# A change to a kernel

A Trainium2 kernel in raw Bass. Each change is traced through the code before it is run; then its result is given, and at the end why.

## The inputs

From the reference program:

~~~python
D_MODEL = 1024
BATCH = 1
SEQ = 128
DEPTH = 1
DEC_BATCH = 1
DEC_SEQ = 512
PAST_LEN = 128
GRID_W = 64
DN_HEADS = 4
DN_DK = 128
DN_DV = 128
DN_WIDTH = DN_HEADS * DN_DV
DN_CHUNK = 64
SHORT_CONV = 3
HY_WIDTH = D_MODEL // 2
HY_SHORT = 3
HY_EMB = 33
HY_FFN = 64
HY_TARGET = 1e-2
HY_FAST_DECAY = 0.3
HY_SLOW_DECAY = 1.5
N_EXPERTS = 16
EC_FACTOR = 2
EXPERT_FF = D_MODEL
N_MOD = 6
ALPHA = (2 * DEPTH) ** 0.25
BETA = (8 * DEPTH) ** -0.25
LN_EPS = 1e-5
RMS_EPS = 1e-6
QKV_WIDTH = 2 * DN_HEADS * DN_DK + DN_WIDTH
IN_SPLITS = (QKV_WIDTH, DN_WIDTH, 2 * DN_HEADS, 2 * DN_HEADS, 3 * HY_WIDTH, 2 * D_MODEL)
N_IN = QKV_WIDTH + DN_WIDTH + 4 * DN_HEADS + 3 * HY_WIDTH + 2 * D_MODEL
kernel_name = 'hybrid_deltanet_hyena_ec_diffusion_step'
~~~

The reference program's inputs, by name, type and shape:

~~~text
x_prompt: float32 [1, 128, 1024]
x_sample: float32 [1, 512, 1024]
state_delta_fwd: float32 [1, 1, 4, 128, 128]
state_delta_bwd: float32 [1, 1, 4, 128, 128]
c: float32 [1, 1024]
c_ctx: float32 [1024]
w_mod: float32 [1, 1024, 6144]
b_mod: float32 [1, 6144]
w_in: float32 [1, 1024, 5648]
conv_a_w: float32 [1, 3, 1536]
a_log: float32 [1, 2, 4]
dt_bias: float32 [1, 2, 4]
gnorm_w: float32 [1, 128]
conv_b_w: float32 [1, 3, 1536]
conv_b_b: float32 [1, 1536]
hy_w1: float32 [1, 33, 64]
hy_b1: float32 [1, 64]
hy_w2: float32 [1, 64, 64]
hy_b2: float32 [1, 64]
hy_w3: float32 [1, 64, 512]
hy_freq: float32 [1, 64]
hy_bias: float32 [1, 512]
w_up_a: float32 [1, 512, 1024]
w_up_b: float32 [1, 512, 1024]
w_out: float32 [1, 1024, 1024]
ln1_g: float32 [1, 1024]
ln1_b: float32 [1, 1024]
w_router: float32 [1, 1024, 16]
w_e_gate: float32 [1, 16, 1024, 1024]
w_e_up: float32 [1, 16, 1024, 1024]
w_e_down: float32 [1, 16, 1024, 1024]
ln2_g: float32 [1, 1024]
ln2_b: float32 [1, 1024]
~~~

## The kernel

This version passes the check below. Parts that the changes do not touch are left out, as marked.

~~~python
from contextlib import ExitStack
import math
import numpy as np
import concourse.bass as bass
from concourse import mybir
F32 = mybir.dt.float32
U32 = mybir.dt.uint32
ALU = mybir.AluOpType
ACT = mybir.ActivationFunctionType
AX = mybir.AxisListType.X
P = 128
D = 1024
KB = D // P
SEQ_S, SEQ_C = 512, 128
TOK = SEQ_S + SEQ_C
NT = TOK // P
ST = SEQ_S // P
HEADS = 4
E = 16
CAP_S, CAP_C = 2 * SEQ_S // E, 2 * SEQ_C // E
ALPHA = 2.0 ** 0.25
HYW = 512
HY_EMB = 33
FREQ_S, FREQ_C = 3 * SEQ_S // 4, 3 * SEQ_C // 4
FT = FREQ_S // P
# ... lines 26 to 31 left out
for _name, _n in (("cond", KB * 2), ("b_mod", 48), ("conv_a", 36), ("conv_b", 36), ("conv_bb", 12), ("skip", 4),
                  ("gnorm", 1), ("a_log", 8), ("dt_bias", 8), ("hy_b1", 1), ("hy_b2", 1), ("hy_freq", 1),
                  ("w_router", KB * 32), ("w_ba", KB * 32), ("hy_w1", 64), ("hy_w2", 64), ("hy_w3", HYW)):
    PK[_name] = (_at, _n)
    _at += _n
# ... lines 37 to 43 stand in the diff
CK_FIRST = CK["tri_f"][0]
CK_N = _at
FEATS_N = TOK + HYW
def filter_features(l):
    f = np.float32
    t = np.linspace(0.0, 1.0, l, dtype=f)[:, None]
    bands = (HY_EMB - 1) // 2
    w = (f(2.0 * math.pi) * np.arange(l, dtype=f) / f(l))[:, None].astype(f)
    ang = (w * np.linspace(1e-4, bands - 1, bands, dtype=f)[None, :]).astype(f)
    return np.concatenate([t, np.cos(ang), -np.sin(ang)], -1).astype(f).T
def constants():
    ck = np.zeros((P, CK_N), np.float32)
    def put(name, v):
        a, n = CK[name]
        ck[:, a:a + n] = np.asarray(v, np.float32).reshape(P, n)
# ... lines 59 to 62 left out
    put("tri_f", up)
    put("tri_b", up.T)
    put("neg_f", np.where(up, 0.0, -1e30))
    put("neg_b", np.where(up.T, 0.0, -1e30))
    lo = np.zeros((P, LEVELS, P))
    for lev in range(LEVELS):
        b = 1 << lev
        same = (i[:, None] // (2 * b)) == (i[None, :] // (2 * b))
        lo[:, lev] = same & ((i[:, None] % (2 * b)) >= b) & ((i[None, :] % (2 * b)) < b)
# ... lines 72 to 78 stand in the diff
    feats = np.zeros((P, FEATS_N), np.float32)
    feats[:HY_EMB, 0:SEQ_S] = filter_features(SEQ_S)
    feats[:HY_EMB, SEQ_S:TOK] = filter_features(SEQ_C)
    deltas = np.abs(np.linspace(math.log(1e-2) / 1.5, math.log(1e-2) / 0.3, HYW, dtype=np.float32))
    feats[:, TOK:] = deltas[None, :]
    def dft(l, nf):
        period = 2 * nf
        ang = 2 * np.pi * ((np.arange(nf) + 0.5)[None, :] * np.arange(l)[:, None] % period) / period
        fwd = np.stack([np.cos(ang), np.sin(ang)], 1)
# ... lines 88 to 112 left out
def build(nc, T, O):
    ctx = ExitStack()
    with ctx:
        def sb(name, cols):
            return ctx.enter_context(nc.sbuf_tensor(name, [P, cols], F32))
        sems = {}
        def sem(name):
            if name not in sems:
                sems[name] = ctx.enter_context(nc.semaphore(name))
            return sems[name]
        SLOT = KB * 512
        ring = sb("ring", 4 * SLOT)
# ... lines 125 to 128 left out
        modT = sb("modT", 96)
        misc = sb("misc", 2700)
        dec = sb("dec", 13 * 40)
        stats = sb("stats", NT * 12 + NT * 2 + NT + 24 + NT * 16)
        bank = [ctx.enter_context(nc.psum_tensor(f"bank{i}", [P, 512], F32)) for i in range(8)]
        def C(name):
            a, n = CK[name]
            return ck[:, a:a + n]
# ... lines 137 to 139 left out
        def reg(a, n):
            return front[:, a:a + n]
        ident, ones = C("ident"), C("ones")
        eps_ln, eps_q, eps_k = (C("eps")[:, i:i + 1] for i in range(3))
        bn = stats[:, 0:NT * 12].rearrange("p (t s) -> p t s", t=NT)
# ... lines 145 to 187 left out
        state = [reg(W0 + 9216 + 512 * r, 512).rearrange("p (h v) -> p h v", h=HEADS) for r in range(2)]
        zT, oG = R[0], R[1]
        sig = reg(W0, 5120).rearrange("p (b t) -> p b t", b=8)
        mixedT = reg(W0 + 5120, 5120).rearrange("p (b t) -> p b t", b=KB)
        uptmp = misc[:, 0:TOK]
        diag = ck[:, CK_FIRST:CK_FIRST + 2048].rearrange("p (c k f) -> p c k f", c=2, k=KB)
        grow = reg(5120, 2048).rearrange("p (c d) -> p c d", c=2)
        lnrow = reg(W0 + 2048, 2048).rearrange("p (j d) -> p j d", j=2)
# ... lines 196 to 232 stand in the diff
        def wslot(s, k=KB):
            return slot(s).rearrange("p (k n) -> p k n", k=k)
        slot_full = [sem(f"slot_full{i}") for i in range(6)]
        w_in = T["w_in"].rearrange("(k p) n -> p k n", p=P)
        w_mod = T["w_mod"].rearrange("(k p) n -> p k n", p=P)
        w_out = T["w_out"].rearrange("(k p) n -> p k n", p=P)
# ... lines 239 to 254 left out
        CH, last_use, fills = {}, [None] * 6, [0] * 6
        loads = []
        for name, s, src, used, value in chunks:
# ... lines 258 to 263 left out
        block = ctx.enter_context(nc.Block())
        @block.sync
        def _(sp):
            sp.dma_start(pk[:, :], T["packed"]).then_inc(sem("loaded"), 16)
            sp.dma_start(feats[0:HY_EMB, 0:TOK], T["const_feats"][0:HY_EMB, 0:TOK]).then_inc(sem("loaded"), 16)
            sp.dma_start(feats[:, TOK:], T["const_feats"][:, TOK:]).then_inc(sem("loaded"), 16)
            sp.dma_start(ck[:, 0:CK_FIRST], T["const_ck"][:, 0:CK_FIRST]).then_inc(sem("loaded"), 16)
            for n, (s, src, before) in enumerate(loads):
                if before:
                    sp.wait_ge(sem(before[0]), before[1])
                dst = slot(s)
                if src.shape[-1] != SLOT:
                    dst = wslot(s, src.shape[1])
                sp.dma_start(dst, src).then_inc(slot_full[s], 16)
                if n == 4:
                    sp.dma_start(h[:, 0:ST, :], T["x_sample"].rearrange("(t p) d -> p t d", p=P)).then_inc(sem("x_in"), 16)
                    sp.dma_start(h[:, ST, :], T["x_prompt"]).then_inc(sem("x_in"), 16)
                    sp.dma_start(posc, T["pos_col"]).then_inc(sem("x_in"), 16)
                    sp.dma_start(posr, T["pos_row"]).then_inc(sem("x_in"), 16)
                if n == 5:
# ... lines 284 to 296 stand in the diff
                        sp.wait_ge(sem("gu_mm"), e * 2 - (1 if s < 2 else 0))
# ... lines 298 to 314 stand in the diff
                for k in range(KB):
                    i = mm(bank[SPREAD_BANKS[which][2 * c + k // 4]][:, P * (k % 4):P * (k % 4) + P], ones,
                           diag[:, c, k, :])
                i.then_inc(sem("spread_mm"), 1)
        def delta_pe(pe, mm):
            tri = (C("tri_f"), C("tri_b"))
# ... lines 321 to 328 left out
            def tile(p, r, src, hh):
                return src[:, hh, P * TILE[r][p]:P * TILE[r][p] + P]
# ... lines 331 to 335 left out
            for p in range(NT):
# ... lines 337 to 340 left out
                for r in range(2):
                    pe.wait_ge(sem(f"dn_LT{r}"), 4 * (p + 1))
                    heads(r, 0, lambda hh, o: pe.transpose(o, dLnT[r][:, hh, :], ident)).then_inc(sem(f"dn_pe{r}"), 1)
                for lev in range(1, LEVELS):
                    for r in range(2):
# ... lines 346 to 350 left out
                        if lev == KT_LEVEL:
                            dve(r, "AT")
                            heads(r, 3, lambda hh, o: pe.transpose(o, tile(p, r, kT, hh), ident)).then_inc(sem(f"dn_pe{r}"), 1)
# ... lines 354 to 388 left out
        def _(pe):
            def mm(out, lhsT, rhs, k=0, n=1):
                return pe.matmul(out, lhsT, rhs, start=(k == 0), stop=(k == n - 1))
            def full(name):
                pe.wait_ge(slot_full[CH[name][0]], CH[name][1])
            def spectrum(table, src, read, per_output):
                for j in range(FT + 1):
# ... lines 396 to 398 left out
                    for out, cs in ((A, 0), (B, 1)):
                        if j < FT:
                            for t in range(ST):
                                at = 2 * FREQ_S * t + FREQ_S * cs + P * j
                                i = mm(out[:, :], table[:, at:at + P], src[:, t, :], t, ST)
                        else:
                            at = 2 * FREQ_S * ST + FREQ_C * cs
                            i = mm(out[0:FREQ_C, :], table[:, at:at + FREQ_C], src[:, ST, :])
                    i.then_inc(sem("spec_mm"), 1)
            def transpose_tokens(src, ready, read):
                for k in range(KB):
# ... lines 410 to 414 left out
                    pe.transpose(bank[k % 2][:, 0:P], src[:, ST, P * k:P * k + P], ident).then_inc(sem(ready), 1)
            pe.wait_ge(sem("loaded"), 64)
            for layer, (w, rows) in enumerate((("hy_w1", HY_EMB), ("hy_w2", 64))):
# ... lines 418 to 421 left out
                mm(bank[2 * layer + 1][0:64, 0:SEQ_C], K(w)[0:rows, :], rhs[0:rows, SEQ_S:TOK]).then_inc(sem("hid_mm"), 1)
# ... lines 423 to 504 left out
            def spread_head(n, v, A, B, spread):
                o = slice(32 * n, 32 * n + 32)
                mm(bank[A][:, :], C("first_row")[o, :], v[o, 0:SEQ_S])
                mm(bank[B][:, 0:SEQ_C], C("first_row")[o, :], v[o, SEQ_S:TOK]).then_inc(sem(spread), 1)
# ... lines 509 to 519 left out
            for cb in range(4):
# ... lines 521 to 525 left out
                for j in range(2):
                    at = 2 * FT * 512 + SEQ_C * j
# ... lines 528 to 569 left out
            pe.wait_ge(sem("dec"), 2)
# ... lines 571 to 574 left out
            pe.wait_ge(sem("dec"), DEC_G)
# ... lines 576 to 579 left out
            mm(bank[2][:, 64:104], ones, d_g).then_inc(sem("gc_mm"), 1)
# ... lines 581 to 585 left out
            pe.wait_ge(sem("dec"), DEC_ALL)
# ... lines 587 to 606 left out
            for half in range(2):
# ... lines 608 to 620 left out
                for b in range(4):
                    n = 4 * half + b
                    if b == 1:
                        pe.wait_ge(sem("zg"), 2 * (12 + 8 * half))
# ... lines 625 to 627 left out
                    for w, src, A, B in (("upa", oG, banks[0], banks[1]), ("upb", ybT, banks[2], banks[3])):
                        for k in range(4):
                            lw = wslot(CH[w][0], 4)[:, k, P * n:P * n + P]
# ... lines 631 to 647 left out
            pe.wait_ge(sem("xn2"), NT)
# ... lines 649 to 658 left out
            for t in range(NT):
                i = pe.transpose(bank[2 if t < ST else 6][:, P * (t % ST):P * (t % ST) + P], lrow[:, P * t:P * t + P], ident)
            i.then_inc(sem("logit_tr"), 1)
            spread_gate(pe, mm, 1)
            pe.wait_ge(sem("probs"), 1)
# ... lines 664 to 762 stand in the diff
            act.wait_ge(sem("loaded"), 64)
            for t in range(NT):
                A(filt[:, t, :], feats[:, TOK:TOK + 512], ACT.Exp, scale=C("offset")[:, t:t + 1]).then_inc(sem("window"), 1)
# ... lines 766 to 769 left out
            A(cond32[:, :, 0:2], K("cond").rearrange("p (k c) -> p k c", k=KB), ACT.Silu).then_inc(sem("cond"), 1)
# ... lines 771 to 773 left out
            for j in range(FT + 1):
                act.wait_ge(sem("spec_mm"), j + 1)
                r = P if j < FT else FREQ_C
                for cs in range(2):
                    A(fspec[0:r, 2 * j + cs, :], bank[4 + 2 * (j % 2) + cs][0:r, :], ACT.Copy).then_inc(sem("fspec"), 1)
# ... lines 779 to 782 left out
            for j in range(2):
                A(filtnorm[:, j, :], bank[1 + j][:, :], ACT.Copy).then_inc(sem("norm_row"), 1)
            act.wait_ge(sem("h"), 2)
            act.dma_start(h_spill.rearrange("p (t d) -> p t d", t=NT), h).then_inc(sem("spilled"), 16)
            def modulate(dst, mm_done, out, sc, sh):
                for k in range(KB):
                    act.wait_ge(sem(mm_done), k + 1)
                    A(dst[:, k, 0:SEQ_S], bank[2 + k % 2][:, :], ACT.Identity, bias=modT[:, sh + k:sh + k + 1],
                      scale=modT[:, sc + k:sc + k + 1]).then_inc(sem(out), 1)
# ... lines 792 to 794 left out
            def tap(n):
# ... lines 796 to 804 left out
                A(d[:, 0:SEQ_S], bank[n % 2][:, :], ACT.Identity, bias=bias, scale=w).then_inc(sem("tap"), 1)
                A(d[:, SEQ_S:TOK], bank[2 + n % 2][:, 0:SEQ_C], ACT.Identity, bias=bias, scale=w).then_inc(sem("tap"), 1)
            def silu(n):
                act.wait_ge(sem("conv"), 4 * (n + 1))
                d = conv_dst[n][:, n % 4, :]
                A(d, d, ACT.Silu).then_inc(sem("qkv_act"), 1)
            def mod_rows(n):
# ... lines 812 to 814 left out
                A(modrow, bank[6][:, :], ACT.Copy).then_inc(sem("mod_row"), 1)
# ... lines 816 to 819 left out
            for t in range(NT):
                act.wait_ge(sem("uutok_mm"), t + 1)
                A(uuTok[:, t, :], bank[4 + t % 2][:, :], ACT.Copy).then_inc(sem("uutok"), 1)
# ... lines 823 to 830 left out
            def root(v, mm_done, count_, out, **kw):
                act.wait_ge(sem(mm_done), count_)
                A(v[:, 0:SEQ_S], bank[4][:, :], ACT.Sqrt, **kw).then_inc(sem(out), 1)
                A(v[:, SEQ_S:TOK], bank[5][:, 0:SEQ_C], ACT.Sqrt, **kw).then_inc(sem(out), 1)
# ... lines 835 to 869 left out
            act.wait_ge(sem("dec"), 2)
            A(d_tmp.rearrange("p (t x) -> p t x", t=NT), ba[:, :, 0:8], ACT.Exp, scale=-1.0).then_inc(sem("dec_act"), 1)
            A(d_expa[:, 0:8], K("a_log"), ACT.Exp).then_inc(sem("dec_act"), 1)
            act.wait_ge(sem("dec"), DEC_NEG)
# ... lines 874 to 876 left out
            for t in range(NT):
                act.wait_ge(sem("vtok_mm"), t + 1)
                A(vtok[:, t, :], bank[(0, 3)[t % 2]][:, :], ACT.Copy).then_inc(sem("vtok"), 1)
            act.wait_ge(sem("dec"), DEC_GC)
# ... lines 881 to 886 left out
            for p in range(NT):
# ... lines 888 to 891 left out
                if p == 0:
                    act.wait_ge(sem("qk_normal"), 16)
                    act.wait_ge(sem("inv_mm"), 4)
                    for r, name in enumerate(("state_delta_fwd", "state_delta_bwd")):
                        act.dma_start(state[r], T[name].rearrange("h k v -> k h v")).then_inc(sem("state_in"), 16)
# ... lines 897 to 903 left out
                for lev in range(1, LEVELS):
                    for r in range(2):
                        pe_(r, f"W{lev}")
                        A(dW[r], bank4(r, 0), ACT.Copy).then_inc(sem(f"dn_act{r}"), 1)
# ... lines 908 to 915 left out
                for r in range(2):
                    pe_(r, "WT")
                    A(dWT[r], bank4(r, 3), ACT.Copy).then_inc(sem(f"dn_act{r}"), 1)
# ... lines 919 to 924 left out
            def gate(n, f, dst):
                act.wait_ge(sem("proj_mm"), n + 1)
                A(dst[:, 0:SEQ_S], bank[n % 2][:, :], f).then_inc(sem("zg"), 1)
                A(dst[:, SEQ_S:TOK], bank[2 + n % 2][:, 0:SEQ_C], f).then_inc(sem("zg"), 1)
# ... lines 929 to 953 left out
            for j, w in enumerate(("ln1_g", "ln1_b")):
                act.dma_start(lnrow[:, j, :], T[w].to_broadcast([P, D])).then_inc(sem("ln1_in"), 16)
            for t in range(NT):
                for j in range(2):
                    act.wait_ge(sem("moments1"), 2 * t + j + 1)
                    A(rstd[:, t:t + 1], mv[:, t, 1:2], ACT.Sqrt, bias=eps_ln).then_inc(sem("root1"), 1)
            modulate(u2T, "xn2T_mm", "u2T", 32, 24)
# ... lines 961 to 999 stand in the diff
            class Stage:
                def __init__(self, name):
                    self.sem, self.n = sem(name), 0
                def add(self, ins):
                    ins.then_inc(self.sem, 1)
                    self.n += 1
                def settle(self):
                    dve.wait_ge(self.sem, self.n)
            dve.wait_ge(sem("loaded"), 64)
            V.memset(misc[:, 2432:2688], 0.0).then_inc(sem("cond"), 1)
# ... lines 1010 to 1038 left out
            bs, ms = Stage("bn"), Stage("moments")
# ... lines 1040 to 1067 left out
            src = bank[7][:, :].rearrange("p (i j x) -> p j i x", i=4, j=4)
# ... lines 1069 to 1073 left out
            def modulate_prompt(dst, mm_done, out, sc, sh):
                for k in range(KB):
                    dve.wait_ge(sem(mm_done), k + 1)
                    V.tensor_scalar(dst[:, k, SEQ_S:TOK], bank[k % 2][:, 0:SEQ_C], modT[:, 48 + sc + k:48 + sc + k + 1],
                                    modT[:, 48 + sh + k:48 + sh + k + 1], ALU.mult, ALU.add).then_inc(sem(out), 1)
# ... lines 1079 to 1203 left out
            ds, pre_E, pre_LT, os_ = ([Stage(f"{v}{r}") for r in range(2)] for v in ("dn_dve", "dn_E", "dn_LT", "dn_o"))
# ... lines 1205 to 1313 left out
            def diagonals(block):
                for c in range(2):
                    for k in range(KB):
                        at = 48 * c + block + k
# ... lines 1318 to 1320 left out
            for n in range(KB):
                if n == 4:
                    for c in range(2):
                        dve.wait_ge(sem("spread_mm"), c + 1)
                        for j in range(2):
                            V.tensor_copy(grow[:, c, 512 * j:512 * j + 512], bank[SPREAD_BANKS[0][2 * c + j]][:, :]).then_inc(sem("gate_row"), 1)
# ... lines 1327 to 1348 left out
            def residual(t, j, src, tmp, gate_, read, out):
                c = slice(512 * j, 512 * j + 512)
                read.add(V.tensor_tensor(tmp[:, c], src[:, :], gate_[:, c], ALU.mult))
                read.settle()
                out.add(V.scalar_tensor_tensor(h[:, t, c], h[:, t, c], ALPHA, tmp[:, c], ALU.mult, ALU.add))
                out.settle()
                bs.add(V.bn_stats(bn[:, t, 6 * j:6 * j + 6], h[:, t, c]))
            def affine_norm(t, stage, root, nroot, out, rows_in, rows):
                bs.settle()
                stage.add(V.bn_aggr(mv[:, t, :], bn[:, t, :]))
                stage.settle()
                dve.wait_ge(sem(rows_in), 32)
                out.add(V.scalar_tensor_tensor(h[:, t, :], h[:, t, :], mv[:, t, 0:1], rows[:, 0, :], ALU.subtract, ALU.mult))
                dve.wait_ge(sem(root), nroot)
                rs.add(V.reciprocal(rstd[:, t:t + 1], rstd[:, t:t + 1]))
                rs.settle()
                out.settle()
# ... lines 1366 to 1378 left out
            V.tensor_copy(lrow[:, SEQ_S:TOK], bank[5][:, 0:SEQ_C]).then_inc(sem("logit_row"), 1)
            dve.wait_ge(sem("logit_tr"), 1)
            s = Stage("logits")
            for b, t0, t1 in ((2, 0, ST), (6, ST, NT)):
                s.add(V.tensor_reduce(logit[:, t0:t1, :], bank[b][:, 0:P * (t1 - t0)].rearrange("p (t j x) -> p t x j", j=4, x=32)[:, :, 0:E],
                                      AX, ALU.add))
            s.settle()
# ... lines 1386 to 1392 stand in the diff
            s.add(V.reciprocal(rsum, rsum))
            s.settle()
            V.tensor_tensor(probs[:, :, 0:E], probs[:, :, 0:E], rsum.unsqueeze(2).to_broadcast([P, NT, E]), ALU.mult) \
                .then_inc(sem("probs"), 1)
            s = Stage("topk")
            dve.wait_ge(sem("prob_tr"), 1)
# ... lines 1399 to 1475 stand in the diff
    for name, k in named:
        n += k
        out[name] = n
# ... lines 1479 to 1484 left out
DVE, DVE_N = steps(("MU", 2), ("PM0", 2), ("P0", 0), *[v for lev in range(1, LEVELS) for v in
                   (*(((f"PM{lev}", 1),) if lev < LEVELS - 1 else ()), (f"P{lev}", 1),
                    *((("AT", 1),) if lev == 1 else ()), *((("QG", 1),) if lev == 2 else ()))], ("VN", 4))
TILE = ((0, 1, 2, 3, 4), (3, 2, 1, 0, 4))
MOD_TRANSPOSE = {3: 1, 7: 2, 11: 3, 15: 4, 19: 5}
# ... lines 1490 to 1497 stand in the diff
    from concourse.bass_utils import run_bass_kernel_spmd as _run
    nc = _bacc.Bacc("TRN2", target_bir_lowering=False, num_devices=1)
    arr = {k: np.ascontiguousarray(v) for k, v in inputs.items()}
# ... lines 1501 to 1503 left out
    for k in ("ln1_g", "ln1_b", "ln2_g", "ln2_b"):
        arrays[k] = arr[k]
    pk = np.zeros((P, PK_N), np.float32)
    def put(name, v):
        a, n = PK[name]
        v = v.reshape(v.shape[0], -1)
        pk[0:v.shape[0], a:a + v.shape[1]] = v
    def blocks(v, n):
# ... lines 1512 to 1519 left out
    put("a_log", np.tile(arr["a_log"].reshape(1, 8), (P, 1)))
    put("dt_bias", np.tile(arr["dt_bias"].reshape(1, 8), (P, 1)))
# ... lines 1522 to 1536 left out
    T = {k: nc.dram_tensor(k + "_dram", v.shape, F32, kind="ExternalInput").ap() for k, v in arrays.items()}
# ... lines 1538 to 1543 left out
~~~

## The check

Each version is built for the chip and then run in the instruction-level simulator with its race detector on. The run must end, and the outputs must be finite and agree with the reference within bounds. A version can fail by a data race, a semaphore race, a deadlock, NaN or inf, wrong values, a read of memory that it has not written, or a refusal by the build. The simulator fills memory that was never written with NaN and refuses most reads of bytes that still belong to an earlier tile. The race detector takes semaphore waits and drains, with what follows from them, as order. Queue order serves between TensorE's matmuls and transposes, except in the row-tile case below; on another engine it does not order a compute instruction's write after an earlier compute instruction's read, whatever the distance. It also counts as data races, when nothing orders them, two engines on one PSUM bank and 32-partition quadrant, reads included; two matmuls from different row tiles of one tiling mode into one bank and quadrant; and two Pool instructions in which different Q7 cores both read or both write the same 16 partitions, the cores being counted from each operand's start partition. A wait on an engine's compute instruction covers its earlier compute instructions. Most reads of SBUF or PSUM bytes last written under another tensor's name are refused, padding included.

## Change 1, to the kernel above

~~~diff
--- before.py
+++ after.py
@@ -37,7 +37,7 @@
 PK_N = _at
 CK = {}
 _at = 0
-for _name, _n in (("ident", P), ("ones", P), ("eps", 4), ("offset", NT), ("iota", CAP_S), ("first_row", P), ("tri_f", P), ("tri_b", P),
+for _name, _n in (("ident", P), ("ones", P), ("eps", 4), ("offset", NT), ("lane_row", P), ("first_row", P), ("tri_f", P), ("tri_b", P),
                   ("neg_f", P), ("neg_b", P), ("mask_lo", LEVELS * P), ("mask_up", LEVELS * P)):
     CK[_name] = (_at, _n)
     _at += _n
@@ -72,7 +72,8 @@
     put("mask_lo", lo)
     put("mask_up", lo.transpose(2, 1, 0))
     put("first_row", (i % 32 == 0)[:, None] * np.ones(P))
-    put("iota", np.tile(np.arange(CAP_S), (P, 1)))
+    quarter_of, lane = i // 32, i % 32
+    put("lane_row", np.tile(np.where(lane < CAP_C, quarter_of, 4 * TOK + CAP_C * quarter_of + lane - CAP_C), (P, 1)))
     put("eps", np.tile([1e-5, 128e-6, 1e-6, 0.0], (P, 1)))
     off = np.concatenate([np.abs(np.arange(l) - l // 2) / (l // 2) for l in (SEQ_S, SEQ_C)])
     put("offset", -off.reshape(NT, P).T)
@@ -196,37 +197,34 @@
         otmp = reg(10240, 2048).rearrange("p (j d) -> p j d", j=2)
         xn2 = reg(0, 5120).rearrange("p (t d) -> p t d", t=NT)
         u2T = reg(5120, 5120).rearrange("p (k t) -> p k t", k=KB)
-        GA = reg(13312, ST * E * CAP_S).rearrange("p (t c) -> p t c", t=ST)
-        GAc = reg(13312 + ST * E * CAP_S, E * CAP_C)
         EW = 18432
-        rrow, mask, count = (reg(EW + 2048 + TOK * i, TOK)[0:16, :] for i in range(3))
+        rrow = reg(EW + 2048, TOK)[0:16, :]
         lrow = reg(EW, TOK)
         logit = reg(EW + TOK, NT * E).rearrange("p (t e) -> p t e", t=NT)
-        top8 = reg(EW + 2048 + 3 * TOK, 8)[0:16, :]
-        g2row = misc[:, 640:2688].rearrange("p (c d) -> p c d", c=2)
-        probs = dec[:, 0:85].rearrange("p (t e) -> p t e", t=NT)
-        slots = dec[:, 85:170].rearrange("p (t e) -> p t e", t=NT)
+        probs = dec[:, 0:80].rearrange("p (t e) -> p t e", t=NT)
         rmax, rsum = dec[:, 170:175], dec[:, 175:180]
+        CAP = CAP_S + CAP_C
+        top_value = misc[0:16, 640:720]
+        top_index = misc[0:16, 720:800].bitcast(U32)
+        top_token = misc[0:16, 800:880]
+        lane_rows = misc[0:16, 880:1136].rearrange("p (c l) -> p c l", c=2)
+        lane_aff = misc[0:16, 1136:1392].rearrange("p (c l) -> p c l", c=2)
+        gather_row = misc[:, 1392:1408].bitcast(U32)
+        add_row = misc[:, 1408:1440].bitcast(U32).rearrange("p (c e) -> p c e", c=2)
+        aff = misc[:, 1440:1472].rearrange("p (c e) -> p c e", c=2)
+        g2s, g2c = misc[:, 1472:1984], misc[:, 1984:2240]
         def ew(a, n, groups=0):
             v = reg(EW + a, n)
             return v.rearrange("p (g c) -> p g c", g=groups) if groups else v
-        xs, xsc = ew(0, 512), ew(512, 256)
+        xg = reg(13312, D)
         xsT, xcT = ew(768, 512, 8), ew(1280, 256, 8)
-        sil, silc = ew(1536, 512), ew(2048, 256)
+        sil, silc = ew(1536, 512), reg(14336, 256)
         hd, hdc = ew(2304, 512), ew(2816, 256)
         hdT, hdcT = ew(3072, 512, 8), ew(3584, 256, 8)
         ys, ysc = ew(3840, 512), ew(4352, 256)
-        Gs = misc[:, 0:256].rearrange("p (t c) -> p t c", t=ST)
-        Gc = misc[:, 256:288]
-        PAIRS = E * CAP_S // P
-        ysAll = ring[:, 0:PAIRS * D].rearrange("p (j d) -> p j d", j=PAIRS)
-        yscAll = ring[:, 2 * SLOT:2 * SLOT + 2 * D].rearrange("p (j d) -> p j d", j=2)
-        ln2row = ring[:, 2 * SLOT + 2 * D:3 * SLOT].rearrange("p (j d) -> p j d", j=2)
-        CT = ring[:, 3 * SLOT:4 * SLOT].rearrange("p (j t) -> p j t", j=PAIRS)
-        CTc = reg(11264, 256).rearrange("p (j t) -> p j t", j=2)
-        ytmp = reg(5120, 2048).rearrange("p (j d) -> p j d", j=2)
-        ys_dram = nc.dram_tensor("ys_dram", [E * CAP_S, D], F32, kind="Internal").ap()
-        ysc_dram = nc.dram_tensor("ysc_dram", [E * CAP_C, D], F32, kind="Internal").ap()
+        ln2row = reg(0, 2048).rearrange("p (j d) -> p j d", j=2)
+        u_dram = nc.dram_tensor("u_dram", [TOK, D], F32, kind="Internal").ap()
+        y_dram = nc.dram_tensor("y_dram", [TOK + CAP_C, D], F32, kind="Internal").ap()
         h_spill = nc.dram_tensor("h_spill", [P, NT * D], F32, kind="Internal").ap()
         def slot(s):
             return ring[:, s * SLOT:(s + 1) * SLOT] if s < 4 else reg(5120 + (s - 4) * SLOT, SLOT)
@@ -284,13 +282,16 @@
                     sp.dma_start(ck[:, CK_FIRST:], T["const_ck"][:, CK_FIRST:]).then_inc(sem("loaded_delta"), 16)
             w_e = [T[w].rearrange("e (k p) n -> p (e k) n", p=P) for w in ("w_e_gate", "w_e_up", "w_e_down")]
             def load(e, s):
-                src = w_e[s // 2][:, bass.ds(e * KB, KB), 512 * (s % 2):512 * (s % 2) + 512]
-                sp.dma_start(wslot(s), src).then_inc(slot_full[s], 16)
+                src = w_e[s // 2][:, bass.ds(e * KB + 4 * (s % 2), 4), :]
+                sp.dma_start(wslot(s, 4), src).then_inc(slot_full[s], 16)
             for s in range(6):
                 sp.wait_ge(sem(last_use[s][0]), last_use[s][1])
                 if s == 4:
                     sp.wait_ge(sem("router_mm"), 1)
                 load(0, s)
+            sp.wait_ge(sem("u_out"), 16 * NT)
+            sp.dma_start(ln2row[:, 0, :], T["ln2_g"].to_broadcast([P, D])).then_inc(sem("ln2_in"), 16)
+            sp.dma_start(ln2row[:, 1, :], T["ln2_b"].to_broadcast([P, D])).then_inc(sem("ln2_in"), 16)
             with sp.Fori(1, E) as e:
                 for s in range(6):
                     if s < 4:
@@ -298,17 +299,9 @@
                     else:
                         sp.wait_ge(sem("down_mm"), e)
                     load(e, s)
-            sp.wait_ge(sem("gu_mm"), 2 * E)
-            sp.dma_start(ln2row[:, 0, :], T["ln2_g"].to_broadcast([P, D])).then_inc(sem("ln2_in"), 16)
-            sp.dma_start(ln2row[:, 1, :], T["ln2_b"].to_broadcast([P, D])).then_inc(sem("ln2_in"), 16)
-            ys_rows = ys_dram.rearrange("(j p) d -> p j d", p=P)
-            ysc_rows = ysc_dram.rearrange("(j p) d -> p j d", p=P)
-            sp.wait_ge(sem("ys"), 2 * E - 1)
-            sp.dma_start(ysAll[:, 0:PAIRS - 1, :], ys_rows[:, 0:PAIRS - 1, :]).then_inc(sem("ys_back"), 16)
-            sp.dma_start(yscAll[:, 0, :], ysc_rows[:, 0, :]).then_inc(sem("ys_back"), 16)
-            sp.wait_ge(sem("ys_out"), 96 * E + 1)
-            sp.dma_start(ysAll[:, PAIRS - 1, :], ys_rows[:, PAIRS - 1, :]).then_inc(sem("ys_last"), 16)
-            sp.dma_start(yscAll[:, 1, :], ysc_rows[:, 1, :]).then_inc(sem("ys_last"), 16)
+            sp.wait_ge(sem("added"), 32 * E)
+            for t in range(NT):
+                sp.dma_start(h[:, t, :], y_dram[P * t:P * t + P, :]).then_inc(sem(f"y_back{t}"), 16)
         def spread_gate(pe, mm, which):
             for c in range(2):
                 pe.wait_ge(sem("diag"), 16 * which + KB * (c + 1))
@@ -664,99 +657,56 @@
             for t in range(NT):
                 i = pe.transpose(bank[6 + t // 4][0:16, P * (t % 4):P * (t % 4) + P], probs[:, t, 0:E], ident)
             i.then_inc(sem("prob_tr"), 1)
-            pe.wait_ge(sem("slot_row"), 1)
-            for t in range(NT):
-                i = pe.transpose(bank[5][:, 16 * t:16 * t + 16], rrow[:, P * t:P * t + P], ident[0:16, 0:16])
-            i.then_inc(sem("slot_tr"), 1)
-            def gather(n):
-                pe.wait_ge(sem("onehot"), 5 * n + 5)
-                for t in range(ST):
-                    for half in range(2):
-                        mm(bank[3][64 * half:64 * half + 64, :], Gs[:, t, :], xn2[:, t, 512 * half:512 * half + 512], t, ST)
-                for q in range(4):
-                    i = mm(bank[4][32 * q:32 * q + 32, 0:256], Gc, xn2[:, ST, 256 * q:256 * q + 256])
-                i.then_inc(sem("gather_mm"), 1)
-            def gather_transpose(n):
-                pe.wait_ge(sem("gathered"), 2 * n + 2)
-                for j in range(4):
-                    pe.transpose(bank[3][:, P * j:P * j + P], xs[:, P * j:P * j + P], ident)
-                for j in range(2):
-                    i = pe.transpose(bank[4][:, P * j:P * j + P], xsc[:, P * j:P * j + P], ident)
+            pe.wait_ge(sem("token_row"), 1)
+            pe.transpose(bank[7][0:CAP, 0:E], top_token, ident[0:E, 0:E]).then_inc(sem("token_tr"), 1)
+            pe.wait_ge(sem("lane_row"), 1)
+            for c in range(2):
+                pe.transpose(bank[5][:, E * (1 + c):E * (2 + c)], lane_rows[:, c, :], ident[0:E, 0:E])
+                i = pe.transpose(bank[5][:, E * (3 + c):E * (4 + c)], lane_aff[:, c, :], ident[0:E, 0:E])
+            i.then_inc(sem("lane_tr"), 1)
+            def gathered_transpose(n):
+                pe.wait_ge(sem("gathered"), 16 * n + 16)
+                for k in range(KB):
+                    i = pe.transpose(bank[3 + k // 4][:, CAP * (k % 4):CAP * (k % 4) + CAP], xg[0:CAP, P * k:P * k + P], ident[0:CAP, 0:CAP])
                 i.then_inc(sem("xT_mm"), 1)
-            pe.wait_ge(sem("g2row"), 4)
-            pe.wait_ge(sem("slots"), 2)
-            gather(0)
-            gather_transpose(0)
+            pe.wait_ge(sem("g2row"), 6)
+            gathered_transpose(0)
+            pe.wait_ge(sem("lane_rows"), 2)
             with pe.Fori(0, E) as e:
-                pe.wait_ge(sem("xT"), e * 4 + 4)
-                for which, out, outc in ((0, bank[0], bank[2][:, 0:256]), (1, bank[1], bank[5][:, 256:512])):
-                    if which:
-                        pe.wait_ge(sem("ys"), e * 2 + 1)
-                    for half in range(2):
-                        pe.wait_ge(slot_full[2 * which + half], e * 16 + (16 * fills[2 * which + half] + 16))
+                def weights(s):
+                    pe.wait_ge(slot_full[s], e * 16 + (16 * fills[s] + 16))
+                def sample(out, xT, s):
                     for k in range(KB):
+                        if k % 4 == 0:
+                            weights(s + k // 4)
                         for half in range(2):
-                            mm(out[64 * half:64 * half + 64, :], xsT[:, k, :], wslot(2 * which + half)[:, k, :], k, KB)
+                            i = mm(out[64 * half:64 * half + 64, :], xT[:, k, :], wslot(s + k // 4, 4)[:, k % 4, 512 * half:512 * half + 512], k, KB)
+                    return i
+                def prompt(out, xT, s):
                     for k in range(KB):
                         for q in range(4):
-                            i = mm(outc[32 * q:32 * q + 32, :], xcT[:, k, :],
-                                   wslot(2 * which + q // 2)[:, k, 256 * (q % 2):256 * (q % 2) + 256], k, KB)
-                    i.then_inc(sem("gu_mm"), 1)
-                gather(e + 1)
-                pe.wait_ge(sem("hid_e"), e * 2 + 2)
+                            i = mm(out[32 * q:32 * q + 32, :], xT[:, k, :], wslot(s + k // 4, 4)[:, k % 4, 256 * q:256 * q + 256], k, KB)
+                    return i
+                pe.wait_ge(sem("xT"), e * 6 + 6)
+                sample(bank[0], xsT, 0).then_inc(sem("gate_mm"), 1)
+                prompt(bank[2][:, 0:256], xcT, 0).then_inc(sem("gu_mm"), 1)
+                sample(bank[1], xsT, 2).then_inc(sem("up_e_mm"), 1)
+                pe.wait_ge(sem("ysc"), e + 1)
+                prompt(bank[5][:, 256:512], xcT, 2).then_inc(sem("gu_mm"), 1)
+                pe.wait_ge(sem("hid_e"), e * 2 + 1)
                 for j in range(4):
                     i = pe.transpose(bank[6][:, P * j:P * j + P], hd[:, P * j:P * j + P], ident)
                 i.then_inc(sem("hidT_mm"), 1)
+                gathered_transpose(e + 1)
+                pe.wait_ge(sem("hid_e"), e * 2 + 2)
                 for j in range(2):
                     i = pe.transpose(bank[2][:, 256 + P * j:256 + P * j + P], hdc[:, P * j:P * j + P], ident)
                 i.then_inc(sem("hidT_mm"), 1)
-                gather_transpose(e + 1)
                 pe.wait_ge(sem("hidT"), e + 1)
-                for half in range(2):
-                    pe.wait_ge(slot_full[4 + half], e * 16 + (16 * fills[4 + half] + 16))
-                for k in range(KB):
-                    for half in range(2):
-                        mm(bank[7][64 * half:64 * half + 64, :], hdT[:, k, :], wslot(4 + half)[:, k, :], k, KB)
+                pe.wait_ge(sem("ys"), e + 1)
+                sample(bank[7], hdT, 4).then_inc(sem("down_s_mm"), 1)
                 pe.wait_ge(sem("hidTc"), e + 1)
-                for k in range(KB):
-                    for q in range(4):
-                        i = mm(bank[5][32 * q:32 * q + 32, 0:256], hdcT[:, k, :],
-                               wslot(4 + q // 2)[:, k, 256 * (q % 2):256 * (q % 2) + 256], k, KB)
-                i.then_inc(sem("down_mm"), 1)
-            pe.wait_ge(sem("weighted"), 5 * E)
-            for j in range(PAIRS):
-                if j >= 4:
-                    pe.wait_ge(sem("ct"), j - 3)
-                for t in range(ST):
-                    i = pe.transpose(bank[(0, 1, 2, 6)[j % 4]][:, P * t:P * t + P], GA[:, t, P * j:P * j + P], ident)
-                i.then_inc(sem("ct_mm"), 1)
-            pe.wait_ge(sem("ct"), PAIRS - 3)
-            for j in range(2):
-                i = pe.transpose(bank[0][:, P * j:P * j + P], GAc[:, P * j:P * j + P], ident)
-            i.then_inc(sem("ct_mm"), 1)
-            pe.wait_ge(sem("ct"), PAIRS)
-            pe.wait_ge(sem("xT"), 4 * E + 4)
-            pe.wait_ge(sem("ys_back"), 32)
-            for n, t in enumerate(SCATTER_ORDER):
-                kn = PAIRS if t < ST else 2
-                if n == 1:
-                    pe.wait_ge(sem("ct"), PAIRS + 1)
-                    pe.wait_ge(sem("ys"), 2 * E + 1)
-                if n == len(SCATTER_ORDER) - 1:
-                    pe.wait_ge(sem("y_read"), 2)
-                steps_ = [(k, half) for k in range(kn) for half in range(2)] if n == 0 else \
-                         [(k, half) for half in range(2) for k in range(kn)]
-                for k, half in steps_:
-                    if n == 0 and k == kn - 1 and half == 0:
-                        pe.wait_ge(sem("ys_last"), 32)
-                    cut = slice(512 * half, 512 * half + 512)
-                    if t < ST:
-                        lw, rhs = CT[:, k, P * t:P * t + P], ysAll[:, k, cut]
-                    else:
-                        lw, rhs = CTc[:, k, :], yscAll[:, k, cut]
-                    i = mm(bank[SCATTER_BANKS[n][half]][:, :], lw, rhs, k, kn)
-                    if k == kn - 1:
-                        i.then_inc(sem("y_mm"), 1)
+                prompt(bank[5][:, 0:256], hdcT, 4).then_inc(sem("down_mm"), 1)
         @block.scalar
         def _(act):
             A = nc.scalar.activation
@@ -961,39 +911,59 @@
             act.wait_ge(sem("logits"), 4)
             lg = probs[:, :, 0:E]
             A(lg, lg, ACT.Exp).then_inc(sem("exp_logits"), 1)
-            for c in range(2):
-                act.wait_ge(sem("spread_mm"), 2 + c + 1)
-                for j in range(2):
-                    A(g2row[:, c, 512 * j:512 * j + 512], bank[SPREAD_BANKS[1][2 * c + j]][:, :], ACT.Copy).then_inc(sem("g2row"), 1)
-            def copy_gathered(n):
-                act.wait_ge(sem("gather_mm"), n + 1)
-                A(xs, bank[3][:, :], ACT.Copy).then_inc(sem("gathered"), 1)
-                A(xsc, bank[4][:, 0:256], ACT.Copy).then_inc(sem("gathered"), 1)
-            copy_gathered(0)
+            act.wait_ge(sem("spread_mm"), 4)
+            for half in range(2):
+                r = slice(64 * half, 64 * half + 64)
+                A(g2s[r, :], bank[SPREAD_BANKS[1][half]][r, :], ACT.Copy).then_inc(sem("g2row"), 1)
+            for q in range(4):
+                r = slice(32 * q, 32 * q + 32)
+                A(g2c[r, :], bank[SPREAD_BANKS[1][2 + q // 2]][r, 256 * (q % 2):256 * (q % 2) + 256], ACT.Copy).then_inc(sem("g2row"), 1)
+            act.wait_ge(sem("xn2"), NT)
+            for t in range(NT):
+                A(h[:, t, :], h[:, t, :], ACT.Copy, scale=ALPHA).then_inc(sem("scaled"), 1)
             with act.Fori(0, E) as e:
+                act.wait_ge(sem("gate_mm"), e + 1)
+                A(sil, bank[0][:, :], ACT.Silu).then_inc(sem("sil"), 1)
                 act.wait_ge(sem("gu_mm"), e * 2 + 1)
-                A(sil, bank[0][:, :], ACT.Silu).then_inc(sem("sil"), 1)
                 A(silc, bank[2][:, 0:256], ACT.Silu).then_inc(sem("sil"), 1)
-                copy_gathered(e + 1)
                 act.wait_ge(sem("hidT_mm"), e * 2 + 1)
                 A(hdT.rearrange("p (h j) s -> p h j s", h=2), by_block(6, 0, 64, 4), ACT.Copy).then_inc(sem("hidT"), 1)
-                act.wait_ge(sem("down_mm"), e + 1)
-                act.wait_ge(sem("ys_out"), e * 96 + 1)
-                A(ys, bank[7][:, :], ACT.Copy).then_inc(sem("ys"), 1)
-                A(ysc, bank[5][:, 0:256], ACT.Copy).then_inc(sem("ys"), 1)
-                act.wait_ge(sem("ys"), e * 2 + 3)
-                for half in range(2):
-                    act.dma_start(ys_dram[bass.ds(e * CAP_S, CAP_S), 512 * half:512 * half + 512],
-                                  ys[64 * half:64 * half + 64, :]).then_inc(sem("ys_out"), 16)
-                for q in range(4):
-                    act.dma_start(ysc_dram[bass.ds(e * CAP_C, CAP_C), 256 * q:256 * q + 256],
-                                  ysc[32 * q:32 * q + CAP_C, :]).then_inc(sem("ys_out"), 16)
-            for n, t in enumerate(SCATTER_ORDER):
-                act.wait_ge(sem("moments2"), n + 1)
+            for t in range(NT):
+                act.wait_ge(sem("moments2"), t + 1)
                 A(rstd[:, t:t + 1], mv[:, t, 1:2], ACT.Sqrt, bias=eps_ln).then_inc(sem("root2"), 1)
-                act.wait_ge(sem("y"), n + 1)
+                act.wait_ge(sem("y"), t + 1)
                 act.dma_start(O[1][P * t:P * t + P, :] if t < ST else O[0], h[:, t, :]).then_inc(sem("out_done"), 16)
             act.wait_ge(sem("out_done"), 16 * (2 + NT))
+        @block.gpsimd
+        def _(pool):
+            for t in range(NT):
+                pool.wait_ge(sem("xn2"), t + 1)
+                pool.dma_start(u_dram[P * t:P * t + P, :], xn2[:, t, :]).then_inc(sem("u_out"), 16)
+            pool.wait_ge(sem("u_out"), 16 * NT)
+            def gather(n):
+                pool.indirect_dma_start(xg[0:CAP, :], None, u_dram,
+                                        bass.IndirectOffsetOnAxis(ap=gather_row[0:CAP, n:n + 1], axis=0)).then_inc(sem("gathered"), 16)
+            pool.wait_ge(sem("gather_row"), 1)
+            gather(0)
+            for t in range(NT):
+                pool.wait_ge(sem("scaled"), t + 1)
+                pool.dma_start(y_dram[P * t:P * t + P, :], h[:, t, :]).then_inc(sem("y_start"), 16)
+            pool.wait_ge(sem("y_start"), 16 * NT)
+            pool.wait_ge(sem("lane_rows"), 2)
+            y_halves = y_dram.rearrange("t (j d) -> (t j) d", j=2)
+            y_quarters = y_dram.rearrange("t (j d) -> (t j) d", j=4)
+            for e in range(E):
+                pool.wait_ge(sem("xT_mm"), e + 1)
+                gather(min(e + 1, E - 1))
+                if e:
+                    pool.wait_ge(sem("added"), 32 * e)
+                    pool.engine_nop().then_inc(sem("ys_free"), 1)
+                pool.wait_ge(sem("ys"), e + 2)
+                pool.indirect_dma_start(y_halves, bass.IndirectOffsetOnAxis(ap=add_row[:, 0, e:e + 1], axis=0), ys, None,
+                                        compute_op=ALU.add).then_inc(sem("added"), 16)
+                pool.wait_ge(sem("ysc"), e + 2)
+                pool.indirect_dma_start(y_quarters, bass.IndirectOffsetOnAxis(ap=add_row[:, 1, e:e + 1], axis=0), ysc, None,
+                                        compute_op=ALU.add).then_inc(sem("added"), 16)
         @block.vector
         def _(dve):
             V = nc.vector
@@ -1386,7 +1356,6 @@
             s.add(V.tensor_reduce(rmax, logit, AX, ALU.max))
             s.settle()
             s.add(V.tensor_tensor(probs[:, :, 0:E], logit, rmax.unsqueeze(2).to_broadcast([P, NT, E]), ALU.subtract))
-            s.add(V.memset(probs[:, :, E:E + 1], 0.0))
             dve.wait_ge(sem("exp_logits"), 1)
             s.add(V.tensor_reduce(rsum, probs[:, :, 0:E], AX, ALU.add))
             s.settle()
@@ -1399,77 +1368,81 @@
             s.add(V.tensor_copy(rrow[:, 0:SEQ_S], bank[6][0:16, :]))
             s.add(V.tensor_copy(rrow[:, SEQ_S:TOK], bank[7][0:16, 0:SEQ_C]))
             s.settle()
-            for a, l, rounds in ((0, SEQ_S, CAP_S // 8), (SEQ_S, SEQ_C, CAP_C // 8)):
-                for _r in range(rounds):
-                    s.add(V.max(top8, rrow[:, a:a + l]))
+            for a, l, at, rounds in ((0, SEQ_S, 0, CAP_S // 8), (SEQ_S, SEQ_C, CAP_S, CAP_C // 8)):
+                row = rrow[:, a:a + l]
+                for r in range(rounds):
+                    eight = slice(at + 8 * r, at + 8 * r + 8)
+                    s.add(V.max(top_value[:, eight], row))
                     s.settle()
-                    s.add(V.match_replace(rrow[:, a:a + l], top8, rrow[:, a:a + l], -1.0))
+                    s.add(V.max_index(top_index[:, eight], top_value[:, eight], row))
+                    s.add(V.match_replace(row, top_value[:, eight], row, -1.0))
                     s.settle()
-            s.add(V.tensor_scalar(mask, rrow, 0.0, None, ALU.is_lt))
-            s.settle()
-            for a, l in ((0, SEQ_S), (SEQ_S, SEQ_C)):
-                s.add(V.tensor_tensor_scan(count[:, a:a + l], mask[:, a:a + l], mask[:, a:a + l], 0.0, ALU.add, ALU.max))
-            s.settle()
-            s.add(V.tensor_tensor(count, count, mask, ALU.mult))
-            s.settle()
-            V.tensor_scalar(rrow, count, -1.0, None, ALU.add).then_inc(sem("slot_row"), 1)
-            dve.wait_ge(sem("slot_tr"), 1)
-            V.tensor_copy(slots[:, :, 0:E], bank[5][:, 0:80].rearrange("p (t e) -> p t e", t=NT)).then_inc(sem("slots"), 1)
-            V.memset(slots[:, :, E:E + 1], -1.0).then_inc(sem("slots"), 1)
+            s.add(V.tensor_copy(top_token[:, 0:CAP_S], top_index[:, 0:CAP_S]))
+            s.add(V.tensor_copy(top_token[:, CAP_S:CAP], top_index[:, CAP_S:CAP]))
+            s.settle()
+            s.add(V.tensor_scalar(top_token[:, CAP_S:CAP], top_token[:, CAP_S:CAP], float(SEQ_S), None, ALU.add))
+            s.settle()
+            V.engine_nop().then_inc(sem("token_row"), 1)
             V.engine_nop().then_inc(sem("ys"), 1)
-            V.engine_nop().then_inc(sem("ys_out"), 1)
-            dve.wait_ge(sem("slots"), 2)
-            def col(v, t, n):
-                return v[:, t, bass.ds(n, 1)]
-            def onehot(n):
-                for t in range(ST):
-                    V.tensor_scalar(Gs[:, t, :], C("iota"), col(slots, t, n), None, ALU.is_equal).then_inc(sem("onehot"), 1)
-                V.tensor_scalar(Gc, C("iota")[:, 0:32], col(slots, ST, n), None, ALU.is_equal).then_inc(sem("onehot"), 1)
+            V.engine_nop().then_inc(sem("ysc"), 1)
+            V.engine_nop().then_inc(sem("ys_free"), 1)
+            for half in range(2):
+                c = slice(64 * half, 64 * half + 64)
+                s.add(V.tensor_scalar(lane_rows[:, 0, c], top_token[:, 0:CAP_S], 2.0, float(half), ALU.mult, ALU.add))
+                s.add(V.tensor_copy(lane_aff[:, 0, c], top_value[:, 0:CAP_S]))
+            s.add(V.tensor_copy(lane_rows[:, 1, :], C("lane_row")[0:16, :]))
+            s.add(V.memset(lane_aff[:, 1, :], 0.0))
+            s.settle()
+            by_lane = [v[:, 1, :].rearrange("p (q l) -> p q l", q=4)[:, :, 0:CAP_C] for v in (lane_rows, lane_aff)]
+            prompt_lanes = [v[:, CAP_S:CAP].unsqueeze(1).to_broadcast([16, 4, CAP_C]) for v in (top_token, top_value)]
+            s.add(V.scalar_tensor_tensor(by_lane[0], prompt_lanes[0], 4.0, by_lane[0], ALU.mult, ALU.add))
+            s.add(V.tensor_copy(by_lane[1], prompt_lanes[1]))
+            s.settle()
+            V.engine_nop().then_inc(sem("lane_row"), 1)
+            dve.wait_ge(sem("token_tr"), 1)
+            V.tensor_copy(gather_row[0:CAP, :], bank[7][0:CAP, 0:E]).then_inc(sem("gather_row"), 1)
+            s.add(V.memset(xcT, 0.0))
+            s.settle()
+            dve.wait_ge(sem("lane_tr"), 1)
+            V.tensor_copy(add_row, bank[5][:, E:3 * E].rearrange("p (c e) -> p c e", c=2)).then_inc(sem("lane_rows"), 1)
+            V.tensor_copy(aff, bank[5][:, 3 * E:5 * E].rearrange("p (c e) -> p c e", c=2)).then_inc(sem("lane_rows"), 1)
+            dve.wait_ge(sem("lane_rows"), 2)
+            dve.wait_ge(sem("g2row"), 6)
             def xT(n):
+                def by_mod(c, block, width):
+                    return modT[:, 48 * c + block:48 * c + block + KB].unsqueeze(2).to_broadcast([P, KB, width])
                 dve.wait_ge(sem("xT_mm"), n + 1)
-                for stage, op in ((0, ALU.mult), (1, ALU.add)):
-                    if stage:
-                        dve.wait_ge(sem("xT"), n * 4 + 2)
-                    for c, (dst, b, blocks, width, halves) in enumerate(((xsT, 3, 4, CAP_S, 2), (xcT, 4, 2, 32, 4))):
-                        src = dst if stage else bank[b][:, 0:P * blocks].rearrange("p (j h s) -> p h j s", j=blocks, s=width)
-                        if stage:
-                            src = src.rearrange("p (h j) s -> p h j s", h=halves)
-                        m = modT[:, 48 * c + (24 if stage else 32):48 * c + (32 if stage else 40)]
-                        m = m.rearrange("p (h j) -> p h j", h=halves).unsqueeze(3).to_broadcast([P, halves, blocks, width])
-                        V.tensor_tensor(dst.rearrange("p (h j) s -> p h j s", h=halves), src, m, op).then_inc(sem("xT"), 1)
-            onehot(0)
+                for c, (dst, a, width) in enumerate(((xsT, 0, CAP_S), (xcT, CAP_S, CAP_C))):
+                    for j in range(2):
+                        src = bank[3 + j][:, 0:4 * CAP].rearrange("p (k s) -> p k s", k=4)[:, :, a:a + width]
+                        V.tensor_tensor(dst[:, 4 * j:4 * j + 4, 0:width], src, by_mod(c, 32, width)[:, 4 * j:4 * j + 4, :], ALU.mult) \
+                            .then_inc(sem("xT"), 1)
+                dve.wait_ge(sem("xT"), n * 6 + 4)
+                for c, (dst, width) in enumerate(((xsT, CAP_S), (xcT, CAP_C))):
+                    V.tensor_tensor(dst[:, :, 0:width], dst[:, :, 0:width], by_mod(c, 24, width), ALU.add).then_inc(sem("xT"), 1)
             xT(0)
             with dve.Fori(0, E) as e:
-                dve.wait_ge(sem("gather_mm"), e + 1)
-                dve.wait_ge(sem("onehot"), e * 5 + 5)
-                onehot(e + 1)
-                for t in range(ST):
-                    V.tensor_scalar(GA[:, t, bass.ds(e * CAP_S, CAP_S)], C("iota"), col(slots, t, e), col(probs, t, e),
-                                    ALU.is_equal, ALU.mult).then_inc(sem("weighted"), 1)
-                V.tensor_scalar(GAc[:, bass.ds(e * CAP_C, CAP_C)], C("iota")[:, 0:CAP_C], col(slots, ST, e), col(probs, ST, e),
-                                ALU.is_equal, ALU.mult).then_inc(sem("weighted"), 1)
+                dve.wait_ge(sem("sil"), e * 2 + 1)
+                dve.wait_ge(sem("up_e_mm"), e + 1)
+                V.tensor_tensor(hd, bank[1][:, :], sil, ALU.mult).then_inc(sem("hid_e"), 1)
                 dve.wait_ge(sem("sil"), e * 2 + 2)
                 dve.wait_ge(sem("gu_mm"), e * 2 + 2)
-                V.tensor_tensor(hd, bank[1][:, :], sil, ALU.mult).then_inc(sem("hid_e"), 1)
                 V.tensor_tensor(hdc, bank[5][:, 256:512], silc, ALU.mult).then_inc(sem("hid_e"), 1)
                 dve.wait_ge(sem("hidT_mm"), e * 2 + 2)
                 V.tensor_copy(hdcT.rearrange("p (h j) s -> p h j s", h=4), by_block(2, 256, 32, 2)).then_inc(sem("hidTc"), 1)
                 xT(e + 1)
-            for j in range(PAIRS + 1):
-                dve.wait_ge(sem("ct_mm"), j + 1)
-                if j < PAIRS:
-                    V.tensor_copy(CT[:, j, :], bank[(0, 1, 2, 6)[j % 4]][:, :]).then_inc(sem("ct"), 1)
-                else:
-                    V.tensor_copy(CTc, bank[0][:, 0:2 * P].rearrange("p (j t) -> p j t", j=2)).then_inc(sem("ct"), 1)
+                dve.wait_ge(sem("down_s_mm"), e + 1)
+                dve.wait_ge(sem("ys_free"), e + 1)
+                V.scalar_tensor_tensor(ys, bank[7][:, :], aff[:, 0, bass.ds(e, 1)], g2s, ALU.mult, ALU.mult).then_inc(sem("ys"), 1)
+                dve.wait_ge(sem("down_mm"), e + 1)
+                V.scalar_tensor_tensor(ysc, bank[5][:, 0:256], aff[:, 1, bass.ds(e, 1)], g2c, ALU.mult, ALU.mult).then_inc(sem("ysc"), 1)
             s = Stage("resid2")
-            m2, yr = Stage("moments2"), Stage("y_read")
-            dve.wait_ge(sem("g2row"), 4)
-            for n, t in enumerate(SCATTER_ORDER):
-                c = 0 if t < ST else 1
+            m2 = Stage("moments2")
+            for t in range(NT):
+                dve.wait_ge(sem(f"y_back{t}"), 16)
                 for j in range(2):
-                    dve.wait_ge(sem("y_mm"), 2 * n + j + 1)
-                    residual(t, j, bank[SCATTER_BANKS[n][j]], ytmp[:, n % 2, :], g2row[:, c, :], yr, s)
-                affine_norm(t, m2, "root2", n + 1, s, "ln2_in", ln2row)
+                    bs.add(V.bn_stats(bn[:, t, 6 * j:6 * j + 6], h[:, t, 512 * j:512 * j + 512]))
+                affine_norm(t, m2, "root2", t + 1, s, "ln2_in", ln2row)
                 V.scalar_tensor_tensor(h[:, t, :], h[:, t, :], rstd[:, t:t + 1], ln2row[:, 1, :], ALU.mult, ALU.add).then_inc(sem("y"), 1)
 def steps(*named):
     out, n = {}, 0
@@ -1490,8 +1463,6 @@
 DEC_NEG, DEC_G, DEC_GC, DEC_ALL = 6, 11, 15, 16
 HY_BLOCK = (4, 5, 6, 7, 8, 9, 10, 11, 0, 1, 2, 3)
 SPREAD_BANKS = ((4, 5, 6, 7), (0, 1, 3, 4))
-SCATTER_ORDER = (0, 4, 1, 2, 3)
-SCATTER_BANKS = ((3, 4), (0, 1), (2, 6), (5, 7), (3, 4))
 _INS = ["w_mod", "w_in", "w_up_a", "w_up_b", "w_out", "w_e_gate", "w_e_up", "w_e_down"]
 def kernel(**inputs):
     import concourse.bacc as _bacc
~~~

### Trace

1. The diff in order.
- Constants: `iota` is replaced by `lane_row` (128 columns).
- Views: GA, CT, ysAll and the slots are dropped. New views are `top_value`, `top_index`, `top_token`, `lane_rows`, `lane_aff`, `gather_row`, `add_row`, `aff`, `g2s` and `g2c` in misc 640..2240. `xg` is at front 13312, `silc` at 14336, `ln2row` at 0. `u_dram` and `y_dram` are new.
- SP: expert weights are cut by K, ln2 loads come earlier, and `y_dram` is read back on `y_back{t}`.
- PE: transposes of tokens and lanes, `gathered_transpose`, and sample and prompt matmuls on banks 0 to 7. The scatter matmuls go.
- ACT: gate rows, `scaled`, silu, hdT.
- Pool: new stream of copies, gathers and accumulating scatters.
- DVE: top-k with `max_index`, lane tables, `xT` with six increments, and `ys`/`ysc` written directly.
- SCATTER tables are removed.

2. Weights. `load` fills slot s with `e*KB + 4*(s%2)`, four k blocks of 1024 columns, 4096 in all, equal to SLOT. `sample` reads `wslot(s + k // 4, 4)[:, k % 4, ...]`. For k=5, s=2 this is slot 3, block 1, which is global k 5. Refill of slots 0 and 1 for e=1 waits `gu_mm` 1, after the gate prompt matmuls. Slots 2 and 3 wait 2, slots 4 and 5 wait `down_mm` 1. These counts close.

3. Are `xn2` columns 0..2047 still needed when ln2 rows land? SP waits `u_out` 80, the full five Pool reads, and earlier `router_mm` 1, which follows the PE transposes needed by the router. Closed.

4. Misc layout: 640+80+80+80=880, +256=1136, +256=1392, +16=1408, +32=1440, +32=1472, +512=1984, +256=2240. No overlap, and the memset at 2432 lies beyond. Earlier tenants of misc in left-out lines cannot be judged.

5. Top-k, round r=0 of the sample row, at=0:
`s.add(V.max(top_value[:, eight], row))`, `s.settle()`,
`s.add(V.max_index(top_index[:, eight], top_value[:, eight], row))`,
`s.add(V.match_replace(row, top_value[:, eight], row, -1.0))`, `s.settle()`.
`max` is complete before both later instructions. `max_index` reads `rrow[:, 0:512]`; `match_replace` writes those same bytes. Is there a wait between them? `Stage.add` only attaches an increment; only `settle` waits. The settle comes after `match_replace`.

6. Can DVE order close that? The stated check says queue order on an engine other than TensorE does not order a write after an earlier read, at any distance. The Trainium skill's VectorE page says the DRAIN between operations is not a data-visibility fence, though its measurements concern read-after-write. No semaphore or explicit drain stands between these two. The write of `row` is therefore unordered after `max_index`'s read. Middle round r=4 and the last sample round r=7 repeat the pair, and the two prompt rounds do so on columns 512..639. The old loop had `max`, `settle`, `match_replace`, so its only earlier reader was waited for. This is a finding.

7. Token tables. `top_token` is settled before `token_row`; PE writes bank 7 `[0:80, 0:16]`, and DVE reads it after `token_tr`. Lane transposes fill bank 5 columns 16..79, read as 16..47 and 48..79. The bank's earlier read by `lrow` precedes DVE's `lane_row` increment. Closed.

8. Pool gathers. `gather(0)` needs `gather_row` and `u_out` 80. In iteration e, `gather(e+1)` waits `xT_mm` e+1, the end of the reads of xg for expert e. At e=15 it repeats expert 15, giving 17 gathers; PE's last wait is 16*16+16=272=17*16. Closed.

9. Banks in the loop. Bank 0 is rewritten at e+1 after `xT` 6(e+1)+6; DVE reached that after waiting `sil`, so ACT has read it. Bank 2's upper half is written after `hid_e` 2e+2, which follows `sil` 2e+2. Bank 5's upper half waits `ysc` e+1; its lower half follows `hid_e` 2e+2. Bank 7 waits `ys` e+1. Banks 3 and 4 are rewritten after all six `xT` increments of expert e. No collision appears.

10. Deadlock question: DVE iteration e waits `ys_free` e+1. For e=0 its own nop gives 1. For e=1, Pool waits `added` 32 and gives 2. For e=15, `added` 480 gives 16. Pool's gather in iteration e follows `ysc` e+1, reached at the end of DVE iteration e-1. PE finishes `down_mm` e before needing that gather. No cycle. The Pool increment cannot occur before DVE's nop, since it needs `ys` 2 first.

11. Scatter indices. Sample lanes name 2*token+half, at most 1023. Prompt lanes name 4*token+q, from 2048 to 2559. Padding names 2560..2623, all distinct and inside 656*4=2624. Sample and prompt rows are disjoint, so the two accumulates in flight do not touch the same rows. Whether the detector takes the whole dynamic destination is not shown.

12. Padding of `y_dram`. The starts write rows 0..639 only; the accumulate reads rows 640..655, never written. The added values are zero (`xcT` cleared, affinity zero), but the destination could hold NaN. Those rows are never read back, so the outputs stay clean. This could be reported, but only later than top-k.

13. Final part. SP waits `added` 512=32*16 before reading rows into h, after Pool's `y_start` 80. Each `y_back{t}` has its own semaphore. `bs.settle()` precedes aggregation. Closed.

14. Ranking. Step 5 is present on every run, in every top-k round, before any expert work; values would most likely be right, but the ordering is missing. Step 12 is second and reached later. The expected first failure is a data race between `max_index` reading `rrow` and `match_replace` overwriting it.

Verdict before the run: it fails with a data race (chance of passing: 12 in 100).

### Result

The version passed the check. It also gave the right result on a Trainium2 chip.

## Why change 1 passed

A near version failed with a data race:

~~~text
PsumBankConflict: PSUM bank conflict (core 0): PE WRITE(bank5) and the earlier DVE READ(bank5) both use PSUM bank 5, partitions 0-31, and nothing orders them: the earlier instruction is DVE instruction #825 and engine PE is only synchronized with DVE instructions through #824.
Prior Instruction I-5766 : DVE TensorCopy wait:S[token_tr]>=1 out=[dt.uint32@misc_set+1392:[[2700, 80], [1, 16]]] in=[dt.float32@bank5_set:[[512, 80], [1, 16]]]  update:S[gather_row]++1
[cut]
~~~

From that version to this one (the hunks that bear on the fault; 6 others are left out):

~~~diff
--- before.py
+++ after.py
@@ -659,5 +659,5 @@
             i.then_inc(sem("prob_tr"), 1)
             pe.wait_ge(sem("token_row"), 1)
-            pe.transpose(bank[5][0:CAP, 0:E], top_token, ident[0:E, 0:E]).then_inc(sem("token_tr"), 1)
+            pe.transpose(bank[7][0:CAP, 0:E], top_token, ident[0:E, 0:E]).then_inc(sem("token_tr"), 1)
             pe.wait_ge(sem("lane_row"), 1)
             for c in range(2):
@@ -1399,5 +1401,5 @@
             V.engine_nop().then_inc(sem("lane_row"), 1)
             dve.wait_ge(sem("token_tr"), 1)
-            V.tensor_copy(gather_row[0:CAP, :], bank[5][0:CAP, 0:E]).then_inc(sem("gather_row"), 1)
+            V.tensor_copy(gather_row[0:CAP, :], bank[7][0:CAP, 0:E]).then_inc(sem("gather_row"), 1)
             s.add(V.memset(xcT, 0.0))
             s.settle()
~~~

The place where a run shows it could break is the token transpose. The near version put it in bank 5, and DVE copied it from there into `gather_row`. PE then waited only for `lane_row`, which DVE increments before that copy, and wrote the lane transposes into bank 5. The message names this: PE WRITE(bank5) against the `token_tr` TensorCopy I-5766, with PE synchronized only through the instruction before it. Different columns do not help. The rule, from the check and the Trainium skill's PSUM page, is one engine per bank and quadrant at a time.

Here both lines use bank 7: `pe.transpose(bank[7][0:CAP, 0:E], top_token, ...)` and the copy. The probability copies out of bank 7 are settled before `token_row`. The next PE write there, `sample(bank[7], hdT, 4)`, comes after PE waited `gathered` 16. Pool issues that gather only after `gather_row`, which the copy increments.

Two other waits of this version match risks that the message does not name; whether the near version had them is not printed. `ysc` is waited before bank 5's upper half is written, so DVE's `ysc` read of the lower half is over. `ys_free` relays `added`, where the kernel before the change mixed a DVE nop with DMA increments on `ys_out`.

The pair `max_index` then `match_replace` passed; no printed line or message shows what the detector took as its order.

The trace in hindsight. The forecast was wrong. Steps 5 and 6 took `V.max_index(...)` followed by `V.match_replace(row, ...)` with no settle as a certain race. The run refutes that certainty. Step 6 quoted from the Trainium skill's VectorE page only that the DRAIN is no data-visibility fence. It granted that the stale-data measurements concern read-after-write, but did not weigh this for the pair, which is a write after a read. Whether the detector orders the pair is not shown.

Step 7 closed bank 7 on `token_tr` alone, which orders only the read after the write. Step 9 closed it on `ys` e+1, but for e=0 the value 1 comes from DVE's nop, before the `gather_row` copy, so it protects nothing there. The chain `gather_row`, `gathered` 16 does, and was printed.

Step 12's second suspicion, accumulating into unwritten padding rows of `y_dram`, stands in the passing version and was not reported. Its rows are indeed never read back. The counts 17*16, 512 and 2624 hold.

To carry over. When a small transpose borrows a PSUM bank, check that PE's next write to any columns of that bank in the same quadrants waits for the increment of the copy out or of a later compute instruction on the copy's engine, or for something that follows from one of these, since a semaphore raised before the copy does not cover it.
